# A change to a kernel

A Trainium2 kernel in raw Bass. Each change is traced through the code before it is run; then its result is given, and at the end why.

## The inputs

From the reference program:

~~~python
D_MODEL = 1024
BATCH = 1
SEQ = 1024
DEPTH = 1
DEC_BATCH = 8
DEC_SEQ = 16
PAST_LEN = 512
CHUNK = 64
QUERY_BLOCK = CHUNK
N_HEADS = 8
HEAD_DIM = 64
ATT_WIDTH = N_HEADS * HEAD_DIM
N_IDX_HEADS = 8
IDX_DIM = 64
MAX_TOPK = 256
D_RNN = D_MODEL
N_RNN_BLOCKS = 8
RNN_BLOCK = D_RNN // N_RNN_BLOCKS
CONV_WIDTH = 4
LRU_C = 8.0
N_GROUPS = 4
EXPERTS_PER_GROUP = 4
N_EXPERTS = N_GROUPS * EXPERTS_PER_GROUP
TOP_K_EXPERTS = 2
D_EXPERT = 256
ROPE_THETA = 10000.0
LN_EPS = 1e-5
DN_ALPHA = (2.0 * DEPTH) ** 0.25
DN_BETA = (8.0 * DEPTH) ** -0.25
SPLITS = (ATT_WIDTH, ATT_WIDTH, ATT_WIDTH, N_IDX_HEADS * IDX_DIM, IDX_DIM, N_IDX_HEADS,
          D_RNN, D_RNN, D_MODEL, D_MODEL)
D_IN_PROJ = int(sum(SPLITS))
SPLIT_POINTS = tuple(int(v) for v in np.cumsum(SPLITS)[:-1])
kernel_name = 'hybrid_dsa_rglru_hmoe_stream'
~~~

The reference program's inputs, by name, type and shape:

~~~text
x_prompt: float32 [1, 1024, 1024]
x_sample: float32 [8, 16, 1024]
cache_k: float32 [1, 8, 512, 8, 64]
cache_v: float32 [1, 8, 512, 8, 64]
cache_k_idx: float32 [1, 8, 512, 64]
state_conv: float32 [1, 8, 3, 1024]
state_h: float32 [1, 8, 1024]
w_in: float32 [1, 1024, 6216]
conv_w: float32 [1, 4, 1024]
conv_b: float32 [1, 1024]
w_rg_a: float32 [1, 8, 128, 128]
b_rg_a: float32 [1, 1024]
w_rg_x: float32 [1, 8, 128, 128]
b_rg_x: float32 [1, 1024]
lru_lambda: float32 [1, 1024]
w_branch_attn: float32 [1, 512, 1024]
w_branch_rnn: float32 [1, 1024, 1024]
w_out: float32 [1, 1024, 1024]
ln1_g: float32 [1, 1024]
ln1_b: float32 [1, 1024]
w_router_group: float32 [1, 1024, 4]
b_router_group: float32 [1, 4]
w_router_expert: float32 [1, 1024, 16]
b_router_expert: float32 [1, 16]
w_gate_up: float32 [1, 16, 1024, 512]
w_down: float32 [1, 16, 256, 1024]
ln2_g: float32 [1, 1024]
ln2_b: float32 [1, 1024]
~~~

## The kernel

This version passes the check below. Parts that the changes do not touch are left out, as marked.

~~~python
import numpy as np
import concourse.bass as bass
from concourse import mybir
D = 1024
KB = D // 128
PROMPT, BATCH_S, SEQ_S, PAST = 1024, 8, 16, 512
TP = PROMPT // 128
TOK = PROMPT + BATCH_S * SEQ_S
TT = TOK // 128
H, HD = 8, 64
CHUNK = 64
LS = PAST + SEQ_S
LK = PAST + 128
NSEL_P, NSEL_S = 256, LS // 4
RB, RC = 3, TOK // 3
E, DE = 16, 256
MS = 192
MR = MS // 2
MT_MAX = TOK // MS
GB, DB = 3, 3
ALPHA = 2.0 ** 0.25
EPS = 1e-5
BIG = 1e30
COL = dict(q=0, k=512, v=1024, qi=1536, ki=2048, xr=2120, gr=3144, ga=4168, gb=5192)
ZIN = 6216
CHUNKS = [("qi", 1536, 256), ("qi", 1792, 256), ("kw", 2048, 72), ("q", 0, 256), ("q", 256, 256),
          ("k", 512, 256), ("k", 768, 256), ("v", 1024, 256), ("v", 1280, 256)]
NCH = len(CHUNKS)
NV = 40
def host_constants():
    half = HD // 2
    freqs = (np.float32(10000.0) ** (-np.arange(half, dtype=np.float32) / np.float32(half))).astype(np.float32)
    pos = np.concatenate([np.arange(PROMPT), PAST + np.tile(np.arange(SEQ_S), BATCH_S)]).astype(np.float32)
# ... lines 34 to 42 left out
    misc = np.concatenate([ident, same_q, of_batch, np.tile(prio[None], (128, 1)), eps], axis=1)
# ... lines 44 to 46 left out
def build(nc, I, O):
    f32, f32r, bf16, i32 = mybir.dt.float32, mybir.dt.float32r, mybir.dt.bfloat16, mybir.dt.int32
    ALU, ACT, AX = mybir.AluOpType, mybir.ActivationFunctionType, mybir.AxisListType
    def sb(name, shape, at, dt=f32):
        return nc.alloc_sbuf_tensor_at(name, shape, dt, offset=at)
    sem_names = {}
    def sem(name):
        sem_names[name] = nc.alloc_semaphore(name)
        return sem_names[name]
    def wait(eng, s, v):
        if not isinstance(v, int) or v > 0:
            eng.wait_ge(s, v)
    A0 = 16512
    at = [A0]
    def small(name, shape, dt=f32, size=4):
        n = size
        for s in shape[1:]:
            n *= s
        t = sb(name, shape, at[0], dt)
        at[0] += (n + 31) // 32 * 32
        return t
    ROPE = small("rope", [128, TT, 128])
    MISC = small("misc", [128, 128 + 128 + 8 + 20 + 1])
    IDB = small("ident_bf16", [128, 128], bf16, 2)
    RBM = small("same_query_of_batch_bf16", [128, BATCH_S, 128], bf16, 2)
    JUNK = sb("compare_out", [128, 1024], at[0] - 2048, bf16)
    VEC = small("channel_vectors", [128, KB, NV])
    HB = small("half_gate_biases", [128, KB, 2])
    SPV = small("lru_rate", [128, KB, 8])
    WI = small("index_head_weights", [128, TT, H])
    RBIAS = small("router_bias", [128, 20])
    THR = small("threshold_bits", [128, 7], i32)
    CAND = small("candidate_bits", [128, 7], i32)
    KEEP = small("kept_bits", [128, 7], i32)
    CNT = small("counts", [128, 7])
    MX = small("row_max", [128, 8 * H + BATCH_S])
    NMX = small("minus_row_max", [128, 8 * H + BATCH_S])
    SUMS = small("row_sum", [128, 8 * H + BATCH_S])
    RSUM = small("inverse_row_sum", [128, 8 * H + BATCH_S])
    RTT = small("rope_tmp", [128, 256])
    A1 = at[0]
    IDENT = MISC[:, 0:128]
    SAMEQ = MISC[:, 128:256]
    OFB = MISC[:, 256:264]
    PRIO = MISC[:, 264:284]
# ... lines 92 to 98 left out
    END = 229344
    XH = sb("x_hi", [128, KB, TOK], XHo, f32r)
    XL = sb("x_lo", [128, KB, TOK], XLo, f32r)
    XIN = sb("x_in", [128, 3, D], R2)
    QT = sb("q_T", [128, 4, TOK], R2)
    KT = sb("k_T", [128, 4, TOK], R2 + 18432)
    QIT = sb("qi_T", [128, 4, TOK], R3)
    V = sb("v", [128, TT, 512], R3)
    KIT = sb("ki_T", [128, TOK], R4)
    QDB = sb("q_sample_pairs", [128, BATCH_S, 4, 32], R4)
# ... lines 109 to 113 left out
    SC = sb("scores", [128, o + LK], R5)
    BDEC = sb("mask_sample_bf16", [128, LK], R5 + 4 * (o + LK), bf16)
    B01 = sb("mask_tiles_0_1", [128, 256], R5 + 4 * (o + LK) + 2 * LK)
    WRAW = sb("w_raw", [128, 2, 4, 256], R6)
    WH = sb("w_hi", [128, 2, KB, 256], R6 + 8192, f32r)
    WL = sb("w_lo", [128, 2, KB, 256], R6 + 8192 + 16384, f32r)
    Z = sb("z", [128, 2, 256], R6 + 40960)
    ROT = sb("roped", [128, 2, 256], R6 + 43008)
    assert R6 + 45056 <= END, (R6 + 45056, END)
    b = R2
    RL = sb("relu_dots", [128, 4, 512], b)
    QDI = sb("qi_sample", [64, BATCH_S, H, SEQ_S], b + 8192)
    WQ = sb("w_query", [128, BATCH_S, 128], b + 12288)
    KIC = sb("ki_cache", [128, 2, 4, 64], b + 16384)
    KDI = sb("ki_cache_T", [64, 2, 512], b + 18432)
    RLD = sb("relu_dots_sample", [128, LK], b + 22528)
    QSEL = sb("wi_spread", [128, 128], b + 32256)
    WCOL = sb("wi_column", [128, BATCH_S], b + 25088)
    VIN = sb("vectors_in", [128, D], b + 25600)
    VTMP = sb("vec_tmp", [128, 10, KB], b + 30720)
    OWN = sb("own_new_keys", [128, 2, 128], b + 31232)
    AH = sb("attn_hi", [128, 4, TOK], R6, f32r)
    AL = sb("attn_lo", [128, 4, TOK], R2, f32r)
    P = sb("p", [128, 2, 1024], R6 + 18432)
    PT = sb("p_T", [128, 2, 1024], R6 + 18432 + 8192)
    ON = sb("attn_out", [128, 2, 512], R6 + 18432 + 16384)
    KC = sb("k_cache", [128, 4, 512], R2 + 36864)
    VC = sb("v_cache", [128, 2, 4, 512], R6 + 18432)
    KTD = sb("k_cache_T", [128, 4, 512], R2 + 36864 + 8192 - 0)
    PD = sb("p_sample", [128, LK], R6 + 18432 + 16384)
    PTD = sb("p_sample_T", [128, 5, 128], R6 + 18432 + 16384 + 2560)
    assert R6 + 18432 + 16384 + 5120 <= END
    RING = END - 12288 - 32
    RRAW = sb("ring_raw", [128, 2, 4, 128], RING)
    RHI = sb("ring_hi", [128, 2, 4, 128], RING + 4096, f32r)
    RLO = sb("ring_lo", [128, 2, 4, 128], RING + 8192, f32r)
    MERG = sb("merged", [128, KB, TOK], R2 + 18432)
    SG = sb("sigmoid", [128, TOK], A0)
    M2 = R2 + 18432 + 36864
    RNN = sb("rnn", [128, KB, TOK], M2)
    RNL = sb("rnn_lo", [128, KB, TOK], M2, f32r)
    W0 = M2 + 36864
    XP = sb("conv_in", [128, 3 + PROMPT + BATCH_S * 19], W0)
    ACC = sb("conv_acc", [128, 3 + PROMPT + BATCH_S * 19], W0 + 4736)
    TI = sb("gate_i", [128, TOK], W0 + 2 * 4736)
    SQ = sb("a_squared", [128, TOK], W0 + 2 * 4736 + 4608)
    assert W0 + 2 * 4736 + 2 * 4608 <= RING, (W0 + 2 * 4736 + 2 * 4608, RING)
    WRG = sb("w_rg", [128, 2, 128], W0 + 2 * 4736 + 2 * 4608)
    OUTC = sb("conv_and_h_out", [128, KB, 36], A1 - 1152)
    OUTR = sb("conv_and_h_rows", [36, D], R2 + 4608)
    XC = sb("conv_out", [128, TOK], R2)
    TA = sb("gate_a", [128, TOK], R2 + 4608)
    AA = sb("decay", [128, TOK], R2 + 9216)
    HH = sb("hidden", [128, TOK], R2 + 13824)
    RNH0 = sb("rnn_hi_0", [128, 4, TOK], R2, f32r)
    RNH1 = sb("rnn_hi_1", [128, 4, TOK], W0, f32r)
    MH = sb("merged_hi", [128, KB, TOK], XHo, f32r)
    ML = sb("merged_lo", [128, KB, TOK], R2 + 18432, f32r)
    YACC = sb("y", [128, TT, D], XLo)
    MT = sb("mix_T", [128, TOK], R2)
    X1T = sb("x1_T", [128, KB, TOK], R2 + 18432)
    LGT = sb("logits_T", [20, TOK], R2 + 8704)
    LNP = sb("ln_params", [128, 4, D], M2)
    C0 = M2 + 16384
    RLG = sb("router", [128, KB, 20], C0)
    LG = sb("logits", [128, TT, 20], C0 + 640)
# ... lines 180 to 182 left out
    BEFORE = sb("earlier_tokens", [128, 128], A0)
    ONES = sb("ones", [128, 128], A0 + 512)
    ST = sb("ln_stats", [128, TT, 54], A0 + 1024)
    SLOTF = sb("slot_f32", [128, 2, TT], A0 + 2976)
    SLOT = sb("slot", [128, 2, TT], A0 + 3072, i32)
    EOFF = sb("expert_offset", [128, 2, E], A0 + 3168)
    NMAXF = sb("largest_expert_f32", [128, 1], A0 + 3296)
    NMAX = sb("largest_expert", [128, 1], A0 + 3328, i32)
    M3 = C0 + 9216
    WG = [sb(f"w_gate_up_{i}", [128, KB, 2 * DE], a) for i, a in enumerate((M3, XHo, XHo + 16384))]
    WD = [sb(f"w_down_{i}", [128, 2, D], M3 + 16384 + 8192 * i) for i in range(DB)]
    assert M3 + 16384 + 8192 * DB <= END
    XG = sb("expert_rows", [MR, 2, 2, D], R2)
    XGT = sb("expert_rows_T", [128, 2, KB, MS], R2 + 18432)
    YE = sb("expert_out", [MR, 2, 2, D], R2 + 30720)
    HE = sb("expert_hidden", [128, 2, 2, MS], R2 + 47104)
    SE = sb("expert_silu", [128, 2, 2, MS], R2 + 50176)
    assert R2 + 50176 + 3072 <= M2
    ZERO = sb("zeros", [MR, D], W0 + 2 * 4736 + 4608)
    YG = sb("gathered_expert_out", [128, 4, 2, D], XHo)
    XS = nc.dram_tensor("x1_by_expert", (E * TOK, D), f32, kind="Internal").ap()
    YS = nc.dram_tensor("y_by_expert", (E * TOK, D), f32, kind="Internal").ap()
    XS_1, YS_1 = [a[0:E * MS, :].rearrange("(e h p) d -> e p h d", e=E, h=2) for a in (XS, YS)]
    XS_N, YS_N = [a[E * MS:, :].rearrange("(e j h p) d -> e j p h d", e=E, j=MT_MAX - 1, h=2) for a in (XS, YS)]
    WG_D = I["w_gate_up"].rearrange("e (k p) n -> e p k n", p=128)
    WD_D = I["w_down"].rearrange("e (k p) n -> e p k n", p=128)
    PS = nc.alloc_psum_tensor("psum", [128, 8, 512], f32)
# ... lines 210 to 219 left out
    s_ddot = sem("ddot")
    s_dexp = sem("dexp")
    s_dmax = sem("dmax")
    s_dot = sem("dot")
# ... lines 224 to 235 left out
    s_kdi = sem("kdi")
# ... lines 237 to 274 left out
    s_setup = sem("setup")
    s_sp = sem("sp")
# ... lines 277 to 280 left out
    s_vc = [sem(f"vc{i}") for i in range(2)]
    s_vec = sem("vec")
    s_vout = sem("vout")
    s_vps = sem("vps")
    s_wcol = sem("wcol")
    s_wl = sem("wl")
    s_wraw = [sem(f"wraw{i}") for i in range(2)]
    s_wrg = sem("wrg")
    s_x1 = sem("x1")
    s_xc = sem("xc")
    s_xh = sem("x_hi_ready")
    s_xin = [sem(f"xin{i}") for i in range(3)]
    s_xl = sem("x_lo_ready")
# ... lines 294 to 297 left out
    s_za = sem("za")
    s_zev = sem("zev")
    s_zt = sem("zt")
    s_ztev = sem("ztev")
# ... lines 302 to 338 left out
    s_ost = sem("overflow_out_stored")
    def w_cols(w, k0, nk, c0):
        return w.rearrange("(k p) n -> p k n", p=128)[:, k0:k0 + nk, c0:c0 + 128]
    pieces = []
# ... lines 343 to 357 left out
    NPIECE = len(pieces)
# ... lines 359 to 368 left out
    def bank_of(i, c):
        return PS[:, 3 * (i % 2) + c, 0:RC]
    def storing(gi):
        return CHUNKS[gi // TT][0] in ("k", "kw")
    def stores_before(gi, parity):
        return len([x for x in range(gi) if storing(x) and x % 2 == parity])
    def turned(gi):
        return len([x for x in range(gi + 1) if CHUNKS[x // TT][0] != "v"])
    NG = TT * NCH
    NTURN = turned(NG - 1)
    B_GI = 3 * TT
    UNITS = [(t, k0, min(512, 128 * (t + 1) - k0)) for t in range(2, TP) for k0 in range(0, 128 * (t + 1), 512)]
    DOTS = [(t, k0, n, h) for (t, k0, n) in UNITS for h in range(H)]
    ND = len(DOTS)
    XT0 = 2 * TT
    reader = {"ga": "act", "ba": "dve", "xr": "act", "gr": "act", "gb": "act", "br": "dve", "mx": "act"}
    def piece_done(p):
        i = max(i for i, b in enumerate(blocks) if b[2] <= p)
        if p == blocks[i][2] + blocks[i][3] - 1:
            return s_set, 3 * (i + 1)
        return s_rused, len([1 for _, _, p0, n in blocks for q in range(p0, p0 + n - 1) if q <= p])
    def reads_until(i, eng):
        return len([b for b in blocks[:i + 1] if reader[b[0]] == eng])
    def mm3(out, ah, al, bh, bl, first, last):
        nc.tensor.matmul(out, ah, bh, start=first, stop=False)
        nc.tensor.matmul(out, al, bh, start=False, stop=False)
        return nc.tensor.matmul(out, ah, bl, start=False, stop=last)
    def wk(name):
        return I["w_in"].rearrange("(k p) n -> p k n", p=128)
    def x_rows(t):
        return I["x_prompt"][128 * t:128 * t + 128, :] if t < TP else I["x_sample"]
    def overflowing(eng):
        return eng.value_load(NMAX[0:1, 0:1], min_val=0, max_val=TOK) > MS
    def route(dve, v, link):
        def bc(x, n):
            return x.unsqueeze(2).broadcast_to([128, TT, n])
        def first_max(x, mx, tmp, tm, hot, prio, n):
            link(v.tensor_reduce(mx, x, AX.X, ALU.max))
            link(v.tensor_tensor(tmp, x, bc(mx, n), ALU.is_equal))
            link(v.tensor_tensor(tmp, tmp, prio.unsqueeze(1).broadcast_to([128, TT, n]), ALU.mult))
            link(v.tensor_reduce(tm, tmp, AX.X, ALU.max))
            link(v.tensor_tensor(hot, tmp, bc(tm, n), ALU.is_equal))
        lg, le = LG[:, :, 0:4], LG[:, :, 4:20]
        first_max(lg, G1[:, 0, :], G4[:, 3, :, :], G1[:, 1, :], G4[:, 0, :, :], PRIO[:, 16:20], 4)
        v.tensor_tensor(G4[:, 1, :, :], lg, bc(G1[:, 0, :], 4), ALU.subtract).then_inc(s_rdif, 1)
        dve.wait_ge(s_rtx, 1)
        link(v.tensor_reduce(G1[:, 2, :], G4[:, 2, :, :], AX.X, ALU.add))
# ... lines 416 to 424 left out
        first_max(lm, G1[:, 8, :], G16[:, 3, :, :], G1[:, 7, :], G16[:, 4, :, :], PRIO[:, 0:16], 16)
        v.tensor_tensor(G1[:, 4, :], G1[:, 8, :], G1[:, 6, :], ALU.subtract).then_inc(s_rdif, 1)
        dve.wait_ge(s_rtx, 2)
        link(v.tensor_scalar(G1[:, 9, :], G1[:, 5, :], 1.0, None, ALU.add))
# ... lines 429 to 431 left out
        hot, before = (G16[:, 2, :, :], G16[:, 4, :, :]), G16[:, 6, :, :]
# ... lines 433 to 450 left out
    with nc.Block() as block:
        @block.sync
        def _(sp):
            sp.dma_start(MISC[:, :], I["c_misc"]).then_inc(s_misc, 16)
            rows = [("conv_w", 4), ("conv_b", 1), ("b_rg_a", 1), ("b_rg_x", 1),
                    ("lru_lambda", 1), ("state_conv", 24), ("state_h", 8)]
            for t in range(TT):
                wait(sp, s_xps, 2 * (t - 2))
                sp.dma_start(XIN[:, t % 3, :], x_rows(t)).then_inc(s_xin[t % 3], 16)
                if t == 2:
                    r = 0
                    for name, n in rows:
                        sp.dma_start(VIN[r:r + n, :], I[name]).then_inc(s_const, 16)
                        r += n
                    sp.dma_start(ROPE[:, :, :], I["c_rope"]).then_inc(s_const, 16)
                    sp.dma_start(RBIAS[:, 0:4], I["b_router_group"].broadcast_to([128, 4])).then_inc(s_const, 16)
                    sp.dma_start(RBIAS[:, 4:20], I["b_router_expert"].broadcast_to([128, 16])).then_inc(s_const, 16)
            def load_chunk(c):
                for half in range(2):
                    wait(sp, s_wl, 2 * (c - 1) + half + 1)
                    c0, w = CHUNKS[c][1:]
                    sp.dma_start(WRAW[:, half, :, 0:w],
                                 I["w_in"].rearrange("(k p) n -> p k n", p=128)[:, 4 * half:4 * half + 4, c0:c0 + w]
                                 ).then_inc(s_wraw[half], 16)
            load_chunk(0)
            load_chunk(1)
            for c, (name, c0, w) in enumerate(CHUNKS):
                if c >= 1 and c + 1 < NCH:
                    load_chunk(c + 1)
                if name == "kw":
                    sp.wait_ge(s_xl, XT0)
# ... lines 482 to 484 left out
                for t in range(TT):
                    gi = TT * c + t
                    if storing(gi):
# ... lines 488 to 491 left out
                        else:
                            dst = O["new_k_idx_prompt"][128 * t:128 * t + 128, :] if t < TP else O["new_k_idx_sample"]
                        sp.dma_start(dst, ROT[:, gi % 2, 0:(256 if name == "k" else 64)]).then_inc(s_kout[gi % 2], 16)
                if c == 3:
                    for b_ in range(2, BATCH_S):
# ... lines 497 to 502 left out
            for t in range(TT):
                sp.wait_ge(s_zev, TT * (NCH - 1) + t + 1)
                dst = O["new_v_prompt"][128 * t:128 * t + 128, :] if t < TP else O["new_v_sample"]
                sp.dma_start(dst, V[:, t, :]).then_inc(s_vout, 16)
            sp.wait_ge(s_vout, 16 * TT)
            sp.wait_ge(s_ot, TP)
# ... lines 509 to 599 left out
        def _(pool):
            g = nc.gpsimd
            step = [0]
            def link(ins):
                step[0] += 1
                ins.then_inc(s_pool, 1)
                pool.wait_ge(s_pool, step[0])
            def split_chunk(c):
                w = CHUNKS[c][2]
                for half in range(2):
                    pool.wait_ge(s_wraw[half], 16 * (c + 1))
                    wait(pool, s_za, TT * (c - 1))
                    ks = slice(4 * half, 4 * half + 4)
                    link(g.tensor_copy(WH[:, c % 2, ks, 0:w], WRAW[:, half, :, 0:w]))
                    g.tensor_tensor(WL[:, c % 2, ks, 0:w], WRAW[:, half, :, 0:w],
                                    WH[:, c % 2, ks, 0:w].bitcast(f32), ALU.subtract).then_inc(s_wl, 1)
            split_chunk(0)
            pool.wait_ge(s_xl, XT0)
            g.memset(WQ[:, :, :], 0.0).then_inc(s_setup, 1)
            for c, (name, c0, w) in enumerate(CHUNKS):
                if c + 1 < NCH:
                    split_chunk(c + 1)
                if name == "v":
                    continue
                nh = 1 if name == "kw" else 4
                for t in range(TT):
                    gi = TT * c + t
                    s = gi % 2
                    if gi == 0:
                        pool.wait_ge(s_const, 16 * 10)
                    pool.wait_ge(s_zev, gi + 1)
                    wait(pool, s_rot, gi)
                    wait(pool, s_zt, gi - 1)
                    if stores_before(gi, s):
                        pool.wait_ge(s_kout[s], 16 * stores_before(gi, s))
                    z = Z[:, s, 0:64 * nh].rearrange("p (h d) -> p h d", h=nh)
                    r = ROT[:, s, 0:64 * nh].rearrange("p (h d) -> p h d", h=nh)
# ... lines 637 to 645 left out
                    else:
                        g.tensor_tensor(r, r, tmp, ALU.add).then_inc(s_rot, 1)
            pool.wait_ge(s_dav, BATCH_S)
            g.memset(ZERO[:, :], 0.0).then_inc(s_zero, 1)
            for p_ in range(NPIECE):
                pool.wait_ge(s_rraw[p_ % 2], 16 * (p_ // 2 + 1))
                if p_ >= 2:
                    pool.wait_ge(*piece_done(p_ - 2))
                link(g.tensor_copy(RHI[:, p_ % 2, :, :], RRAW[:, p_ % 2, :, :]))
                g.tensor_tensor(RLO[:, p_ % 2, :, :], RRAW[:, p_ % 2, :, :],
                                RHI[:, p_ % 2, :, :].bitcast(f32), ALU.subtract).then_inc(s_rlo, 1)
            pool.wait_ge(s_slot, 1)
            with pool.If(overflowing(pool)):
                pool.wait_ge(s_st, 16 * 4)
                g.memset(XG[:, 0, 0, :], 0.0).then_inc(s_oz, 1)
                pool.wait_ge(s_of, 16 * E * (MT_MAX - 1) * 2)
            pool.wait_ge(s_fill, 16 * 2 * E)
            for t in range(TT):
                for c in range(2):
                    g.indirect_dma_start(XS, bass.IndirectOffsetOnAxis(SLOT[:, c, t:t + 1], 0), YACC[:, t, :], None
                                         ).then_inc(s_scat, 16)
            for i in range(2):
                pool.wait_ge(s_yst[i], 16 * (E // 2))
            def gather(ys):
                for t in range(TT):
                    wait(pool, s_comb, t - 3)
                    for c in range(2):
                        g.indirect_dma_start(YG[:, t % 4, c, :], None, ys,
                                             bass.IndirectOffsetOnAxis(SLOT[:, c, t:t + 1], 0)).then_inc(s_yg[t % 4], 16)
# ... lines 675 to 677 left out
            with pool.If(n_max > MS):
                pool.wait_ge(s_ost, 16 * E * (MT_MAX - 1))
                gather(YS)
        @block.tensor
        def _(pe):
# ... lines 683 to 698 left out
            pe.wait_ge(s_xl, XT0)
            pe.wait_ge(s_vec, 1)
            def transpose_group(gi):
                j = turned(gi)
                pe.wait_ge(s_rot, gi + 1)
                wait(pe, s_ztev, j - 2)
                for k in range(1 if CHUNKS[gi // TT][0] == "kw" else 2):
                    last = tr(PS[:, 4 + (j - 1) % 2, 128 * k:128 * k + 128], ROT[:, gi % 2, 128 * k:128 * k + 128], IDENT)
                last.then_inc(s_zt, 1)
            def indexer():
                pe.wait_ge(s_ztev, turned(B_GI - 1))
                for d, (t, k0, n, h) in enumerate(DOTS):
                    hp, r = h // 2, 64 * (h % 2)
                    wait(pe, s_relu, d - 3)
                    mm(PS[:, 4 + d % 4, 0:n], QIT[r:r + 64, hp, 128 * t:128 * t + 128],
                       KIT[r:r + 64, k0:k0 + n], start=True, stop=True).then_inc(s_dot, 1)
                pe.wait_ge(s_relu, ND)
                pe.wait_ge(s_wcol, 1)
                mm(PS[:, 4, 0:BATCH_S], QSEL[:, :], OFB, start=True, stop=True).then_inc(s_dps, 1)
                pe.wait_ge(s_wcol, 2)
                for b_ in range(BATCH_S):
                    pe.wait_ge(s_kic[b_ % 2], 16 * (b_ // 2 + 1))
                    wait(pe, s_kdi, b_)
                    for j in range(4):
                        last = tr(PS[0:64, 5, 128 * j:128 * j + 128], KIC[:, b_ % 2, j, :], IDENT)
                    last.then_inc(s_kit, 1)
                    pe.wait_ge(s_kdi, b_ + 1)
                    wait(pe, s_rld, b_)
                    q = QDI[:, b_, :, :].rearrange("d h q -> d (h q)")
                    mm(PS[:, 6, :], q, KDI[:, b_ % 2, :], start=True, stop=True)
                    mm(PS[:, 7, 0:128], q, KIT[0:64, PROMPT:TOK], start=True, stop=True).then_inc(s_ddot, 1)
                    pe.wait_ge(s_rld, b_ + 1)
                    mm(PS[:, 2, :], WQ[:, b_, :], RLD[:, 0:512], start=b_ == 0, stop=b_ == BATCH_S - 1)
                    mm(PS[:, 3, 0:128], WQ[:, b_, :], RLD[:, 512:LK], start=b_ == 0,
                       stop=b_ == BATCH_S - 1).then_inc(s_dacc, 1)
                pe.wait_ge(s_dsc, 1)
            for c, (name, c0, w) in enumerate(CHUNKS):
                pe.wait_ge(s_wl, 2 * (c + 1))
                for t in range(TT):
                    gi = TT * c + t
                    if gi == B_GI:
                        for g2 in (gi - 2, gi - 1):
                            transpose_group(g2)
                        indexer()
                    wait(pe, s_zev, gi - 3)
                    ts = slice(128 * t, 128 * t + 128)
                    for k in range(KB):
                        last = mm3(PS[:, gi % 4, 0:w], XH[:, k, ts], XL[:, k, ts], WH[:, c % 2, k, 0:w],
                                   WL[:, c % 2, k, 0:w], k == 0, k == KB - 1)
                    last.then_inc(s_za, 1)
                    if gi >= 2 and CHUNKS[(gi - 2) // TT][0] != "v" and not B_GI <= gi < B_GI + 2:
                        transpose_group(gi - 2)
            pe.wait_ge(s_ztev, NTURN)
            pe.wait_ge(s_zev, NG)
            for i in range(TP * H + 3):
# ... lines 754 to 790 left out
            for b_ in range(BATCH_S):
                pe.wait_ge(s_kc, 16 * (b_ + 1))
                for hp in range(4):
                    wait(pe, s_kctev, 4 * b_ + hp - 1)
                    for j in range(4):
                        last = tr(PS[:, 4 + hp % 2, 128 * j:128 * j + 128], KC[:, j, 128 * hp:128 * hp + 128], IDENT)
# ... lines 797 to 824 left out
            for i, (kind, n, p0, np_) in enumerate(blocks):
# ... lines 826 to 858 left out
                if kind == "gr":
                    pe.wait_ge(s_xc, n + 1)
                    pe.wait_ge(s_wrg, 32 * (n + 1))
                    for gt in range(2):
                        for c in range(RB):
                            j = 6 * n + 3 * gt + c
                            wait(pe, s_gate, j - 1)
                            mm(PS[:, 6 + j % 2, 0:RC], WRG[:, gt, :], XC[:, RC * c:RC * c + RC],
                               start=True, stop=True).then_inc(s_rg, 1)
                if kind == "mx":
                    for t in range(TT):
# ... lines 870 to 883 left out
            def router(c):
                pe.wait_ge(s_x1t, 6 * (c + 1))
                wait(pe, s_lgt, c - 1)
                for k in range(KB):
                    last = mm(PS[0:20, 4 + c % 2, 0:RC], RLG[:, k, :], X1T[:, k, RC * c:RC * c + RC],
                              start=k == 0, stop=k == KB - 1)
                last.then_inc(s_lgp, 1)
# ... lines 891 to 909 left out
            mm(PS[:, 5, 0:TT * E], ONES[:, :], G16[:, 6, :, :].rearrange("p t e -> p (t e)"), start=False, stop=True)
            mm(PS[:, 5, TT * E:TT * E + E], ONES[:, :], G16[:, 7, 0, :], start=True, stop=True).then_inc(s_pos, 1)
            def turn(e):
                pe.wait_ge(s_xgl[e % 2], 16 * (e // 2 + 1))
                for s in range(4):
                    wait(pe, s_xgt, 4 * e + s - 1)
                    for k in range(2):
                        for h in range(2):
                            c = MS * k + MR * h
                            last = tr(PS[:, 4 + s % 2, c:c + MR],
                                      XG[:, e % 2, h, 128 * (2 * s + k):128 * (2 * s + k) + 128], IDENT[0:MR, 0:MR])
                    last.then_inc(s_xt, 1)
            def gate_up(wg, xgt, bank):
                for m in range(4):
                    for k in range(KB):
                        last = mm(PS[:, bank + m // 2, MS * (m % 2):MS * (m % 2) + MS], wg[:, k, 128 * m:128 * m + 128],
                                  xgt[:, k, :], start=k == 0, stop=k == KB - 1)
                    yield m, last
# ... lines 928 to 971 left out
        def _(act):
            a_ = nc.scalar.activation
            step = [0]
            def link(ins):
                step[0] += 1
                ins.then_inc(s_act, 1)
                act.wait_ge(s_act, step[0])
            for i in range(XT0):
                act.wait_ge(s_xps, i + 1)
                t, hf = divmod(i, 2)
                a_(XH[:, 4 * hf:4 * hf + 4, 128 * t:128 * t + 128],
                   PS[:, i % 4, :].rearrange("p (k n) -> p k n", k=4), ACT.Copy).then_inc(s_xh, 1)
            act.wait_ge(s_vec, 1)
            lam = VEC[:, :, 7]
            link(a_(VTMP[:, 0, :], lam, ACT.Abs))
# ... lines 987 to 989 left out
            def store_turned(gi):
                c, t = divmod(gi, TT)
                name, c0, _ = CHUNKS[c]
                j = turned(gi)
                act.wait_ge(s_zt, j)
                ps = PS[:, 4 + (j - 1) % 2, :]
                ts = slice(128 * t, 128 * t + 128)
                if name == "kw":
                    a_(KIT[:, ts], ps[:, 0:128], ACT.Copy).then_inc(s_ztev, 1)
                    return
                hp0 = (c0 - COL[name]) // 128
                if t < TP or name == "k":
                    dst = {"q": QT, "k": KT, "qi": QIT}[name]
                    a_(dst[:, hp0:hp0 + 2, ts], ps[:, 0:256].rearrange("p (k n) -> p k n", k=2), ACT.Copy).then_inc(s_ztev, 1)
                    return
                for hp in range(2):
                    for r in range(2):
                        src = ps[64 * r:64 * r + 64, 128 * hp:128 * hp + 128].rearrange("p (b q) -> p b q", q=SEQ_S)
                        if name == "qi":
                            dst = QDI[:, :, 2 * (hp0 + hp) + r, :]
                        else:
                            dst = QDB[64 * r:64 * r + 64, :, hp0 + hp, SEQ_S * r:SEQ_S * r + SEQ_S]
                        last = a_(dst, src, ACT.Copy)
                last.then_inc(s_ztev, 1)
            def indexer():
                for d, (t, k0, n, h) in enumerate(DOTS):
                    act.wait_ge(s_dot, d + 1)
                    wait(act, s_sc, d - 3)
                    a_(RL[:, d % 4, 0:n], PS[:, 4 + d % 4, 0:n], ACT.Relu, scale=HD ** -0.5).then_inc(s_relu, 1)
                for b_ in range(BATCH_S):
                    act.wait_ge(s_kit, b_ + 1)
                    wait(act, s_ddot, b_ - 1)
                    a_(KDI[:, b_ % 2, :], PS[0:64, 5, :], ACT.Copy).then_inc(s_kdi, 1)
                    act.wait_ge(s_ddot, b_ + 1)
                    wait(act, s_dacc, b_)
                    a_(RLD[:, :], PS[:, 6:8, :].rearrange("p a b -> p (a b)")[:, 0:LK], ACT.Relu,
                       scale=HD ** -0.5).then_inc(s_rld, 1)
            act.wait_ge(s_xl, XT0)
            for gi in range(NG + 2):
                if gi == B_GI:
                    store_turned(gi - 2)
                    store_turned(gi - 1)
                    indexer()
                if gi < NG:
                    c, t = divmod(gi, TT)
                    name, c0, w = CHUNKS[c]
                    act.wait_ge(s_za, gi + 1)
                    ps = PS[:, gi % 4, :]
                    if name == "v":
                        if c == NCH - 2 and t == 0:
                            act.wait_ge(s_dacc, BATCH_S)
                        a_(V[:, t, c0 - COL["v"]:c0 - COL["v"] + 256], ps[:, 0:256], ACT.Copy).then_inc(s_zev, 1)
                    else:
                        wait(act, s_rot, gi - 1)
                        if name == "kw":
                            a_(WI[:, t, :], ps[:, 64:72], ACT.Copy, scale=H ** -0.5)
                            a_(Z[:, gi % 2, 0:64], ps[:, 0:64], ACT.Copy).then_inc(s_zev, 1)
                        else:
                            a_(Z[:, gi % 2, :], ps[:, 0:256], ACT.Copy).then_inc(s_zev, 1)
                if gi == B_GI:
                    act.wait_ge(s_sc, ND)
# ... lines 1051 to 1057 left out
            for i in range(TP * H + 3):
# ... lines 1059 to 1066 left out
                if 1 <= i <= TP * H and (i - 1) % 2 == 0:
# ... lines 1068 to 1070 left out
                    wait(act, s_av, a - 1)
                    a_(PT[:, 0, 0:n], PS[:, 4:6, :].rearrange("p a b -> p (a b)")[:, 0:n], ACT.Copy).then_inc(s_ptev[0], 1)
                if i % H == 2 and i > H:
                    t = i // H - 1
                    act.wait_ge(s_ot, t + 1)
                    a_(AH[:, :, 128 * t:128 * t + 128], PS[:, 7, :].rearrange("p (k n) -> p k n", k=4),
                       ACT.Copy).then_inc(s_ah, 1)
            for b_ in range(BATCH_S):
                for hp in range(4):
                    act.wait_ge(s_kct, 4 * b_ + hp + 1)
                    if hp == 0:
                        wait(act, s_dqk, b_)
                    a_(KTD[:, hp, :], PS[:, 4 + hp % 2, :], ACT.Copy).then_inc(s_kctev, 1)
                a = TP * H + b_
                act.wait_ge(s_dmax, b_ + 1)
# ... lines 1086 to 1091 left out
                a_(PTD[:, :, :], PS[:, 2:4, :].rearrange("p a b -> p (a b)")[:, 0:LK].rearrange("p (k n) -> p k n", k=5),
                   ACT.Copy).then_inc(s_dptev, 1)
                act.wait_ge(s_dav, b_ + 1)
                for r in range(2):
# ... lines 1096 to 1101 left out
            for i, (kind, n, p0, np_) in enumerate(blocks):
                if reader[kind] == "act":
                    for c in range(RB):
# ... lines 1105 to 1107 left out
                        if kind in ("ga", "gb"):
                            if c == 0:
                                wait(act, s_vblk, n if kind == "ga" else KB + n)
                            last = a_(SG[:, cs], ps, ACT.Sigmoid)
                        elif kind == "gr":
# ... lines 1113 to 1141 left out
                if kind == "gr":
# ... lines 1143 to 1159 left out
                    if n == KB - 1:
                        for k in range(KB):
# ... lines 1162 to 1164 left out
                            dst = (RNH0 if k < 4 else RNH1)[:, k % 4, :]
                            a_(dst, RNN[:, k, :], ACT.Copy).then_inc(s_rh, 1)
                if kind == "gb" and n == KB - 1:
                    for k in range(KB):
                        act.wait_ge(s_vblk, 2 * KB - (KB - 1 - k))
                        if k == 0:
                            act.wait_ge(s_set, 3 * i + 3)
                        a_(MH[:, k, :], MERG[:, k, :], ACT.Copy).then_inc(s_mhi, 1)
                if kind == "mx" and n == KB - 1:
                    act.wait_ge(s_oc, 1)
                    for hf in range(2):
                        a_(OUTR[:, 512 * hf:512 * hf + 512], PS[0:36, 6 + hf, :], ACT.Copy).then_inc(s_or, 1)
                    act.wait_ge(s_var, 1)
                    a_(ST[:, :, 50:51], ST[:, :, 49:50], ACT.Sqrt, bias=MISC[:, 284:285]).then_inc(s_std, 1)
            def store_logits(c):
                act.wait_ge(s_lgp, c + 1)
                a_(LGT[:, RC * c:RC * c + RC], PS[0:20, 4 + c % 2, 0:RC], ACT.Copy).then_inc(s_lgt, 1)
            for j in range(2 * TT):
                t, hf = divmod(j, 2)
                act.wait_ge(s_x1p, j + 1)
                a_(X1T[:, 4 * hf:4 * hf + 4, 128 * t:128 * t + 128],
                   PS[:, j % 4, :].rearrange("p (k n) -> p k n", k=4), ACT.Copy).then_inc(s_x1t, 1)
                if j in (9, 15):
                    store_logits(j // 6 - 1)
# ... lines 1189 to 1194 left out
            def store_turned_rows(e):
                for s in range(4):
                    act.wait_ge(s_xt, 4 * e + s + 1)
                    if s == 0:
                        wait(act, s_gu, e - 1)
                    a_(XGT[:, e % 2, 2 * s:2 * s + 2, :], PS[:, 4 + s % 2, 0:2 * MS].rearrange("p (k n) -> p k n", k=2),
                       ACT.Copy).then_inc(s_xgt, 1)
            store_turned_rows(0)
            for e in range(E):
# ... lines 1204 to 1209 left out
                if e < TT:
                    if e == 0:
                        act.wait_ge(s_scat, 16 * 2 * TT)
                    a_(YACC[:, e, :], YACC[:, e, :], ACT.Copy, scale=ALPHA).then_inc(s_alpha, 1)
            with act.If(overflowing(act)):
                with act.Fori(0, E * (MT_MAX - 1)) as tile:
# ... lines 1216 to 1226 left out
        def _(dve):
            v = nc.vector
            step = [0]
            def link(ins):
                step[0] += 1
                ins.then_inc(s_dve, 1)
                dve.wait_ge(s_dve, step[0])
            for i in range(XT0):
# ... lines 1235 to 1237 left out
                v.tensor_tensor(XL[:, ks, ts], PS[:, i % 4, :].rearrange("p (k n) -> p k n", k=4),
                                XH[:, ks, ts].bitcast(f32), ALU.subtract).then_inc(s_xl, 1)
            dve.wait_ge(s_vps, 1)
            v.tensor_copy(VEC[:, :, :], PS[:, 4, 0:KB * NV].rearrange("p (k n) -> p k n", k=KB)).then_inc(s_vec, 1)
            dve.wait_ge(s_vec, 1)
            v.tensor_scalar(HB[:, :, :], VEC[:, :, 5:7], 0.5, None, ALU.mult)
            T_ = lambda j: VTMP[:, j, :]
# ... lines 1245 to 1258 left out
            v.tensor_scalar(SPV[:, :, 0], T_(6), -4.0, None, ALU.mult)
            v.tensor_scalar(SPV[:, :, 1], T_(6), 4.0, None, ALU.mult)
            link(v.tensor_copy(IDB[:, :], IDENT))
            v.memset(B01[64:128, :], 0.0)
            v.memset(B01[0:64, 0:192], 0.0)
            v.memset(B01[0:64, 192:256], -BIG)
            for d, (t, k0, n, h) in enumerate(DOTS):
                dve.wait_ge(s_relu, d + 1)
                if d == 0:
                    dve.wait_ge(s_zev, B_GI)
                sc = SC[:, SOFF[t] + k0:SOFF[t] + k0 + n]
                if h == 0:
                    v.tensor_scalar(sc, RL[:, d % 4, 0:n], WI[:, t, 0:1], None, ALU.mult).then_inc(s_sc, 1)
                else:
                    dve.wait_ge(s_sc, d)
                    v.scalar_tensor_tensor(sc, RL[:, d % 4, 0:n], WI[:, t, h:h + 1], sc, ALU.mult, ALU.add).then_inc(s_sc, 1)
            dve.wait_ge(s_sc, ND)
# ... lines 1276 to 1278 left out
            v.tensor_tensor(QSEL[:, :].rearrange("p (h q) -> p h q", h=H), SAMEQ.rearrange("p (h q) -> p h q", h=H),
                            WI[:, TP, :].unsqueeze(2).broadcast_to([128, H, SEQ_S]), ALU.mult).then_inc(s_wcol, 1)
            dve.wait_ge(s_dps, 1)
            link(v.tensor_copy(WCOL[:, :], PS[:, 4, 0:BATCH_S]))
            dve.wait_ge(s_setup, 1)
            for b_ in range(BATCH_S):
                cs = slice(SEQ_S * b_, SEQ_S * b_ + SEQ_S)
# ... lines 1286 to 1299 left out
            def count():
                for j, (t, o_, n, c0_) in enumerate(tiles):
                    link(v.tensor_scalar(JUNK[:, 0:n], SC[:, o_:o_ + n], CAND[:, j:j + 1].bitcast(f32), c0_, ALU.is_ge,
                                         ALU.add, accum_out=CNT[:, j:j + 1]))
# ... lines 1304 to 1325 left out
            for i in range(TP * H + 3):
# ... lines 1327 to 1351 left out
                if i % H == 2 and i > H:
                    t = i // H - 1
                    dve.wait_ge(s_ah, t + 1)
                    v.tensor_tensor(AL[:, :, 128 * t:128 * t + 128], PS[:, 7, :].rearrange("p (k n) -> p k n", k=4),
                                    AH[:, :, 128 * t:128 * t + 128].bitcast(f32), ALU.subtract).then_inc(s_al, 1)
            for b_ in range(BATCH_S):
                a = TP * H + b_
# ... lines 1359 to 1370 left out
            for i, (kind, n, p0, np_) in enumerate(blocks):
# ... lines 1372 to 1379 left out
                if kind == "br":
# ... lines 1381 to 1388 left out
                    if n == KB - 1:
                        for k in range(KB):
                            dve.wait_ge(s_mhi, k + 1)
                            v.tensor_tensor(ML[:, k, :], MERG[:, k, :], MH[:, k, :].bitcast(f32), ALU.subtract).then_inc(s_msp, 1)
                if kind == "ba" and n == KB - 1:
                    v.memset(XP[:, 0:3], 0.0).then_inc(s_xp0, 1)
# ... lines 1395 to 1434 left out
                    def block_stats(j):
                        n_, t_ = divmod(j, TT)
                        dve.wait_ge(s_mix, j + 1)
                        return v.bn_stats(ST[:, t_, 6 * n_:6 * n_ + 6], YACC[:, t_, 128 * n_:128 * n_ + 128])
# ... lines 1439 to 1506 left out
_DEPTH_FREE = {
# ... lines 1508 to 1514 left out
_OUTPUTS = [
# ... lines 1516 to 1522 left out
def kernel(**inputs):
# ... lines 1524 to 1526 left out
    arrays, I, O = {}, {}, {}
    data = {k: np.ascontiguousarray(np.asarray(inputs[k]).reshape(s)) for k, s in _DEPTH_FREE.items()}
    data.update(host_constants())
    for name, a in data.items():
        arrays["in_" + name] = a
        I[name] = nc.dram_tensor("in_" + name, a.shape, mybir.dt.from_np(a.dtype), kind="ExternalInput").ap()
    for name, shape, _ in _OUTPUTS:
        O[name] = nc.dram_tensor("out_" + name, shape, mybir.dt.float32, kind="ExternalOutput").ap()
# ... lines 1535 to 1538 left out
~~~

## The check

Each version is built for the chip and then run in the instruction-level simulator with its race detector on. The run must end, and the outputs must be finite and agree with the reference within bounds. A version can fail by a data race, a semaphore race, a deadlock, NaN or inf, wrong values, a read of memory that it has not written, or a refusal by the build. The simulator fills memory that was never written with NaN and refuses most reads of bytes that still belong to an earlier tile.

## Change 1, to the kernel above

~~~diff
--- before.py
+++ after.py
@@ -122,14 +122,15 @@
     assert R6 + 45056 <= END, (R6 + 45056, END)
     b = R2
     RL = sb("relu_dots", [128, 4, 512], b)
-    QDI = sb("qi_sample", [64, BATCH_S, H, SEQ_S], b + 8192)
+    QDI = sb("qi_sample", [128, BATCH_S, H, SEQ_S], b + 8192)
     WQ = sb("w_query", [128, BATCH_S, 128], b + 12288)
     KIC = sb("ki_cache", [128, 2, 4, 64], b + 16384)
-    KDI = sb("ki_cache_T", [64, 2, 512], b + 18432)
+    KDI = sb("ki_cache_T", [128, 2, 512], b + 18432)
     RLD = sb("relu_dots_sample", [128, LK], b + 22528)
     QSEL = sb("wi_spread", [128, 128], b + 32256)
     WCOL = sb("wi_column", [128, BATCH_S], b + 25088)
     VIN = sb("vectors_in", [128, D], b + 25600)
+    KIZ = sb("ki_T_below", [128, TOK], b + 25600)
     VTMP = sb("vec_tmp", [128, 10, KB], b + 30720)
     OWN = sb("own_new_keys", [128, 2, 128], b + 31232)
     AH = sb("attn_hi", [128, 4, TOK], R6, f32r)
@@ -284,6 +285,7 @@
     s_vps = sem("vps")
     s_wcol = sem("wcol")
     s_wl = sem("wl")
+    s_wh = sem("wh")
     s_wraw = [sem(f"wraw{i}") for i in range(2)]
     s_wrg = sem("wrg")
     s_x1 = sem("x1")
@@ -381,6 +383,7 @@
     DOTS = [(t, k0, n, h) for (t, k0, n) in UNITS for h in range(H)]
     ND = len(DOTS)
     XT0 = 2 * TT
+    DVE_SPLITS = 4
     reader = {"ga": "act", "ba": "dve", "xr": "act", "gr": "act", "gb": "act", "br": "dve", "mx": "act"}
     def piece_done(p):
         i = max(i for i, b in enumerate(blocks) if b[2] <= p)
@@ -454,10 +457,18 @@
             sp.dma_start(MISC[:, :], I["c_misc"]).then_inc(s_misc, 16)
             rows = [("conv_w", 4), ("conv_b", 1), ("b_rg_a", 1), ("b_rg_x", 1),
                     ("lru_lambda", 1), ("state_conv", 24), ("state_h", 8)]
+            def load_chunk(c):
+                for half in range(2):
+                    wait(sp, s_wl, 2 * (c - 1) + half + 1)
+                    c0, w = CHUNKS[c][1:]
+                    sp.dma_start(WRAW[:, half, :, 0:w],
+                                 I["w_in"].rearrange("(k p) n -> p k n", p=128)[:, 4 * half:4 * half + 4, c0:c0 + w]
+                                 ).then_inc(s_wraw[half], 16)
             for t in range(TT):
                 wait(sp, s_xps, 2 * (t - 2))
                 sp.dma_start(XIN[:, t % 3, :], x_rows(t)).then_inc(s_xin[t % 3], 16)
                 if t == 2:
+                    load_chunk(0)
                     r = 0
                     for name, n in rows:
                         sp.dma_start(VIN[r:r + n, :], I[name]).then_inc(s_const, 16)
@@ -465,14 +476,6 @@
                     sp.dma_start(ROPE[:, :, :], I["c_rope"]).then_inc(s_const, 16)
                     sp.dma_start(RBIAS[:, 0:4], I["b_router_group"].broadcast_to([128, 4])).then_inc(s_const, 16)
                     sp.dma_start(RBIAS[:, 4:20], I["b_router_expert"].broadcast_to([128, 16])).then_inc(s_const, 16)
-            def load_chunk(c):
-                for half in range(2):
-                    wait(sp, s_wl, 2 * (c - 1) + half + 1)
-                    c0, w = CHUNKS[c][1:]
-                    sp.dma_start(WRAW[:, half, :, 0:w],
-                                 I["w_in"].rearrange("(k p) n -> p k n", p=128)[:, 4 * half:4 * half + 4, c0:c0 + w]
-                                 ).then_inc(s_wraw[half], 16)
-            load_chunk(0)
             load_chunk(1)
             for c, (name, c0, w) in enumerate(CHUNKS):
                 if c >= 1 and c + 1 < NCH:
@@ -604,25 +607,24 @@
                 step[0] += 1
                 ins.then_inc(s_pool, 1)
                 pool.wait_ge(s_pool, step[0])
-            def split_chunk(c):
+            def low_chunk(c, half):
                 w = CHUNKS[c][2]
-                for half in range(2):
-                    pool.wait_ge(s_wraw[half], 16 * (c + 1))
-                    wait(pool, s_za, TT * (c - 1))
-                    ks = slice(4 * half, 4 * half + 4)
-                    link(g.tensor_copy(WH[:, c % 2, ks, 0:w], WRAW[:, half, :, 0:w]))
-                    g.tensor_tensor(WL[:, c % 2, ks, 0:w], WRAW[:, half, :, 0:w],
-                                    WH[:, c % 2, ks, 0:w].bitcast(f32), ALU.subtract).then_inc(s_wl, 1)
-            split_chunk(0)
+                pool.wait_ge(s_wh, 2 * c + half + 1)
+                ks = slice(4 * half, 4 * half + 4)
+                g.tensor_tensor(WL[:, c % 2, ks, 0:w], WRAW[:, half, :, 0:w],
+                                WH[:, c % 2, ks, 0:w].bitcast(f32), ALU.subtract).then_inc(s_wl, 1)
             pool.wait_ge(s_xl, XT0)
+            pool.wait_ge(s_vec, 1)
+            for half in (QDI[64:128, :, :, :], KDI[64:128, :, :], KIT[64:128, :], KIZ[0:64, :]):
+                link(g.memset(half, 0.0))
             g.memset(WQ[:, :, :], 0.0).then_inc(s_setup, 1)
             for c, (name, c0, w) in enumerate(CHUNKS):
-                if c + 1 < NCH:
-                    split_chunk(c + 1)
-                if name == "v":
-                    continue
                 nh = 1 if name == "kw" else 4
                 for t in range(TT):
+                    if DVE_SPLITS <= c + 1 < NCH and t in (1, 4):
+                        low_chunk(c + 1, t // 4)
+                    if name == "v":
+                        continue
                     gi = TT * c + t
                     s = gi % 2
                     if gi == 0:
@@ -707,11 +709,11 @@
                 last.then_inc(s_zt, 1)
             def indexer():
                 pe.wait_ge(s_ztev, turned(B_GI - 1))
+                pe.wait_ge(s_setup, 1)
                 for d, (t, k0, n, h) in enumerate(DOTS):
-                    hp, r = h // 2, 64 * (h % 2)
                     wait(pe, s_relu, d - 3)
-                    mm(PS[:, 4 + d % 4, 0:n], QIT[r:r + 64, hp, 128 * t:128 * t + 128],
-                       KIT[r:r + 64, k0:k0 + n], start=True, stop=True).then_inc(s_dot, 1)
+                    mm(PS[:, 4 + d % 4, 0:n], QIT[:, h // 2, 128 * t:128 * t + 128],
+                       (KIZ if h % 2 else KIT)[:, k0:k0 + n], start=True, stop=True).then_inc(s_dot, 1)
                 pe.wait_ge(s_relu, ND)
                 pe.wait_ge(s_wcol, 1)
                 mm(PS[:, 4, 0:BATCH_S], QSEL[:, :], OFB, start=True, stop=True).then_inc(s_dps, 1)
@@ -726,20 +728,21 @@
                     wait(pe, s_rld, b_)
                     q = QDI[:, b_, :, :].rearrange("d h q -> d (h q)")
                     mm(PS[:, 6, :], q, KDI[:, b_ % 2, :], start=True, stop=True)
-                    mm(PS[:, 7, 0:128], q, KIT[0:64, PROMPT:TOK], start=True, stop=True).then_inc(s_ddot, 1)
+                    mm(PS[:, 7, 0:128], q, KIT[:, PROMPT:TOK], start=True, stop=True).then_inc(s_ddot, 1)
                     pe.wait_ge(s_rld, b_ + 1)
                     mm(PS[:, 2, :], WQ[:, b_, :], RLD[:, 0:512], start=b_ == 0, stop=b_ == BATCH_S - 1)
                     mm(PS[:, 3, 0:128], WQ[:, b_, :], RLD[:, 512:LK], start=b_ == 0,
                        stop=b_ == BATCH_S - 1).then_inc(s_dacc, 1)
                 pe.wait_ge(s_dsc, 1)
             for c, (name, c0, w) in enumerate(CHUNKS):
-                pe.wait_ge(s_wl, 2 * (c + 1))
                 for t in range(TT):
                     gi = TT * c + t
                     if gi == B_GI:
                         for g2 in (gi - 2, gi - 1):
                             transpose_group(g2)
                         indexer()
+                    if t == 0:
+                        pe.wait_ge(s_wl, 2 * (c + 1))
                     wait(pe, s_zev, gi - 3)
                     ts = slice(128 * t, 128 * t + 128)
                     for k in range(KB):
@@ -976,7 +979,14 @@
                 step[0] += 1
                 ins.then_inc(s_act, 1)
                 act.wait_ge(s_act, step[0])
+            def high_chunk(c, half):
+                w, ks = CHUNKS[c][2], slice(4 * half, 4 * half + 4)
+                act.wait_ge(s_wraw[half], 16 * (c + 1))
+                wait(act, s_za, TT * (c - 1))
+                a_(WH[:, c % 2, ks, 0:w], WRAW[:, half, :, 0:w], ACT.Copy).then_inc(s_wh, 1)
             for i in range(XT0):
+                if i in (8, 12):
+                    high_chunk(0, (i - 8) // 4)
                 act.wait_ge(s_xps, i + 1)
                 t, hf = divmod(i, 2)
                 a_(XH[:, 4 * hf:4 * hf + 4, 128 * t:128 * t + 128],
@@ -995,7 +1005,8 @@
                 ps = PS[:, 4 + (j - 1) % 2, :]
                 ts = slice(128 * t, 128 * t + 128)
                 if name == "kw":
-                    a_(KIT[:, ts], ps[:, 0:128], ACT.Copy).then_inc(s_ztev, 1)
+                    a_(KIT[0:64, ts], ps[0:64, 0:128], ACT.Copy)
+                    a_(KIZ[64:128, ts], ps[64:128, 0:128], ACT.Copy).then_inc(s_ztev, 1)
                     return
                 hp0 = (c0 - COL[name]) // 128
                 if t < TP or name == "k":
@@ -1006,7 +1017,7 @@
                     for r in range(2):
                         src = ps[64 * r:64 * r + 64, 128 * hp:128 * hp + 128].rearrange("p (b q) -> p b q", q=SEQ_S)
                         if name == "qi":
-                            dst = QDI[:, :, 2 * (hp0 + hp) + r, :]
+                            dst = QDI[0:64, :, 2 * (hp0 + hp) + r, :]
                         else:
                             dst = QDB[64 * r:64 * r + 64, :, hp0 + hp, SEQ_S * r:SEQ_S * r + SEQ_S]
                         last = a_(dst, src, ACT.Copy)
@@ -1019,7 +1030,7 @@
                 for b_ in range(BATCH_S):
                     act.wait_ge(s_kit, b_ + 1)
                     wait(act, s_ddot, b_ - 1)
-                    a_(KDI[:, b_ % 2, :], PS[0:64, 5, :], ACT.Copy).then_inc(s_kdi, 1)
+                    a_(KDI[0:64, b_ % 2, :], PS[0:64, 5, :], ACT.Copy).then_inc(s_kdi, 1)
                     act.wait_ge(s_ddot, b_ + 1)
                     wait(act, s_dacc, b_)
                     a_(RLD[:, :], PS[:, 6:8, :].rearrange("p a b -> p (a b)")[:, 0:LK], ACT.Relu,
@@ -1033,6 +1044,8 @@
                 if gi < NG:
                     c, t = divmod(gi, TT)
                     name, c0, w = CHUNKS[c]
+                    if t in (0, 3) and c + 1 < NCH:
+                        high_chunk(c + 1, t // 3)
                     act.wait_ge(s_za, gi + 1)
                     ps = PS[:, gi % 4, :]
                     if name == "v":
@@ -1262,10 +1275,21 @@
             v.memset(B01[64:128, :], 0.0)
             v.memset(B01[0:64, 0:192], 0.0)
             v.memset(B01[0:64, 192:256], -BIG)
+            def low_chunk(c):
+                w = CHUNKS[c][2]
+                for half in range(2):
+                    ks = slice(4 * half, 4 * half + 4)
+                    dve.wait_ge(s_wh, 2 * c + half + 1)
+                    v.tensor_tensor(WL[:, c % 2, ks, 0:w], WRAW[:, half, :, 0:w], WH[:, c % 2, ks, 0:w].bitcast(f32),
+                                    ALU.subtract).then_inc(s_wl, 1)
+            for c in range(DVE_SPLITS - 1):
+                low_chunk(c)
             for d, (t, k0, n, h) in enumerate(DOTS):
                 dve.wait_ge(s_relu, d + 1)
                 if d == 0:
                     dve.wait_ge(s_zev, B_GI)
+                if d == 8:
+                    low_chunk(DVE_SPLITS - 1)
                 sc = SC[:, SOFF[t] + k0:SOFF[t] + k0 + n]
                 if h == 0:
                     v.tensor_scalar(sc, RL[:, d % 4, 0:n], WI[:, t, 0:1], None, ALU.mult).then_inc(s_sc, 1)
~~~

### Trace

1. Hunks in order.
 - Buffers: QDI and KDI grow from 64 to 128 partitions; KIZ is added at R2+25600.
 - Semaphore `s_wh` is new. `DVE_SPLITS = 4`.
 - SP: `load_chunk` is defined earlier, and chunk 0 loads at x tile t == 2.
 - Pool: it loses the WH copies, splits WL only for chunks 4 to 8, gains four memsets and an `s_vec` wait.
 - PE: full 128-row index matmuls using KIT/KIZ, an `s_setup` wait, and the `s_wl` wait moved behind the indexer.
 - ACT: `high_chunk` writes WH; the kw turn is divided between KIT and KIZ; QDI and KDI writes are limited to 0:64.
 - DVE: WL for chunks 0 to 2 before DOTS, chunk 3 at d == 8.

2. Bytes from R2. KIZ is 1152*4 = 4608 bytes, 25600 to 30208. WCOL ends at 25120, VTMP starts at 30720, OWN at 31232. Only VIN (25600 to 29696) lies under it in this phase. QDI, 8192 to 12288, lies on XIN's third slot. KDI is 18432 to 22528, between KIC and RLD. QT and KT also cover these bytes, but are written for q and k chunks, which start at gi 27 and 45.

3. Can the memsets destroy VIN or XIN? Pool first waits `s_xl` at 18, reached when all x tiles have gone through PSUM, so XIN has been read. Then `pool.wait_ge(s_vec, 1)`: VEC is copied from the turned VIN after `s_vps`. ACT also waits `s_vec` before any KIZ write. Both overlaps are closed by those waits.

4. Are all 128 rows written before PE reads them?
 - KIT has 0:64 from ACT and 64:128 from memset; KIZ is the reverse.
 - ACT issues `a_(KIT[0:64, ts], ...)` without an increment, then the KIZ copy with `s_ztev`. The Trainium skill's PSUM page states that ScalarE is strict FIFO and that engine-attached updates fire on completion, so the second covers the first.
 - The memsets are each linked, then WQ's memset raises `s_setup`, on which PE waits before dot 0.
 - QDI 64:128 and KDI 64:128 are covered by the same wait. ACT writes only 0:64 of either, so no row has two writers.

5. Are the dots right? Head h = 2hp + r has its queries in rows 64r of `QIT[:, h // 2]`. For h = 0, KIT supplies keys in 0:64 and zeros below. For h = 1, KIZ supplies zeros in 0:64 and keys in 64:128. The old code read KIT[64:128] as keys, so the turned kw tile holds the keys in both halves. QIT for t = 2 to 7 is written in all rows, so zero never meets NaN. The sample product adds zero times zero. Values hold.

6. WRAW, one buffer per half. Load c waits `s_wl` at 2(c-1)+half+1, raised by the low split of the same half of c-1. That split waited `s_wh` at 2(c-1)+half+1, so ACT's read is finished too. For chunk 0 the thresholds are -1 and 0, and `wait` skips them.

7. WH and WL slots. `high_chunk(c)` waits `s_za` at 9(c-1), the end of chunk c-2, the last user of slot c % 2. Chunk 3: 18. Chunk 8: 63. The low split has lost its own `s_za` wait, but `s_wh` carries it, since ACT met that wait before writing.

8. Early deadlock? ACT high(0) at i = 8 and 12 needs only chunk 0's DMAs, which need no compute. DVE low(0) then raises `s_wl` to 2, releasing load(1). ACT high(1) is at gi 0 and 3, high(2) at 9 and 12, high(3) at 18 and 21. DVE low(0..2) follows them, with no printed DVE duty in between. PE's wait of 2 for chunk 0 is met by DVE after VEC setup, which depends on no chunk beyond chunk 0's DMAs.

9. Around gi 27. PE runs the indexer before waiting `s_wl` at 8. DVE reaches d = 8 with `s_wh` already 8, because ACT issued high(3) before its indexer. `s_wl` becomes 8, so SP leaves load(4), which stands behind its index-cache loads of the kw chunk. DVE does not need PE's main loop, so no cycle. If PE still waited for 8 ahead of the indexer, d = 8 would never come; the move `if t == 0` after `indexer()` avoids it.

10. Middle and last trips. ACT at gi 27 does high(4,0), `s_wh` = 9; Pool at c = 3, t = 1 does low. ACT at gi 30 does high(4,1), needing for its preceding tile `s_rot` at 28; Pool has work through gi 30 before its t = 4 wait, so it supplies that. For c = 6, load(7) follows the stores of chunk 5, whose last is gi 53. Pool's rotation of 53 needs `s_zev` 54 and `s_zt` 52, and ACT has issued gi 53 and turned tiles through 51 before it asks for load(7) at gi 54. In v, Pool runs low(8) at c = 7, t = 1 and 4 ahead of `continue`. At c = 8 nothing is requested. `s_wl` ends at 18.

11. Two engines raise `s_wl`: can Pool's ninth precede DVE's eighth? Pool waits `s_wh` at 9, issued by ACT after its indexer. That indexer waits `s_sc` up to ND-4, increments which DVE makes after low(3) at d = 8. The Vector queue is strict FIFO, so 7 and 8 are past. Waits of 7 and 8 can therefore only be met by DVE.

12. Does the Pool's single `s_setup` inc still serve DVE? It follows WQ's memset as before. Are new operands legal? Pool touches SBUF only; ACT's KIT, KIZ and KDI copies stay in their partition range at starts 0 and 64; ACT writing f32r is also how XH is made.

13. Later reuse: KT over KDI and KIZ is written from gi 45; by then ACT has passed `s_ddot` and `s_dot` counts covering PE's reads. QDB over KIT comes at gi 35, likewise after them. The zero fill of QDB is in lines left out and the diff does not alter it.

14. Weighing: no fault follows from the printed lines. The riskiest new access is DVE's low(3) inside DOTS with a shared `s_wl`, closed by PE's moved wait and by ACT's `s_sc` waits ahead of high(4,0). KIZ over VIN is next, closed by `s_vec`. The forecast is a pass.

Verdict before the run: it passes the check (chance of passing: 84 in 100).

### Result

The version passed the check.

## Why change 1 passed

A near version deadlocked:

~~~text
DeadlockException: Deadlock detected!
simulate(): machine quiescent with 15 timeline(s) still parked — deadlock:
  Core 0: ACT waits for PE, PE waits for PL, PL waits for ACT.
  The program has branches, so an instruction said to be still to come may never run.
  Core 0: ACT is stuck at I-12149 (Activation, kernel.py:1008): zt (Sem199) is 25 and must be >= 26. PE I-3112 (Matmult, ker
~~~

From that version to this one (the hunks that bear on the fault; 2 others are left out):

~~~diff
--- before.py
+++ after.py
@@ -608,11 +608,10 @@
                 ins.then_inc(s_pool, 1)
                 pool.wait_ge(s_pool, step[0])
-            def low_chunk(c):
+            def low_chunk(c, half):
                 w = CHUNKS[c][2]
-                for half in range(2):
-                    pool.wait_ge(s_wh, 2 * c + half + 1)
-                    ks = slice(4 * half, 4 * half + 4)
-                    g.tensor_tensor(WL[:, c % 2, ks, 0:w], WRAW[:, half, :, 0:w],
-                                    WH[:, c % 2, ks, 0:w].bitcast(f32), ALU.subtract).then_inc(s_wl, 1)
+                pool.wait_ge(s_wh, 2 * c + half + 1)
+                ks = slice(4 * half, 4 * half + 4)
+                g.tensor_tensor(WL[:, c % 2, ks, 0:w], WRAW[:, half, :, 0:w],
+                                WH[:, c % 2, ks, 0:w].bitcast(f32), ALU.subtract).then_inc(s_wl, 1)
             pool.wait_ge(s_xl, XT0)
             pool.wait_ge(s_vec, 1)
@@ -621,10 +620,10 @@
             g.memset(WQ[:, :, :], 0.0).then_inc(s_setup, 1)
             for c, (name, c0, w) in enumerate(CHUNKS):
-                if DVE_SPLITS <= c + 1 < NCH:
-                    low_chunk(c + 1)
-                if name == "v":
-                    continue
                 nh = 1 if name == "kw" else 4
                 for t in range(TT):
+                    if DVE_SPLITS <= c + 1 < NCH and t in (1, 4):
+                        low_chunk(c + 1, t // 4)
+                    if name == "v":
+                        continue
                     gi = TT * c + t
                     s = gi % 2
@@ -737,5 +736,4 @@
                 pe.wait_ge(s_dsc, 1)
             for c, (name, c0, w) in enumerate(CHUNKS):
-                pe.wait_ge(s_wl, 2 * (c + 1))
                 for t in range(TT):
                     gi = TT * c + t
@@ -744,4 +742,6 @@
                             transpose_group(g2)
                         indexer()
+                    if t == 0:
+                        pe.wait_ge(s_wl, 2 * (c + 1))
                     wait(pe, s_zev, gi - 3)
                     ts = slice(128 * t, 128 * t + 128)
~~~

The easiest place to break is the start of chunk 3, gi 27. DVE computes chunk 3's low half only inside the indexer: `if d == 8: low_chunk(DVE_SPLITS - 1)`. Reaching it needs `s_relu` at 9, which needs PE's dots. PE must therefore enter `indexer()` with `s_wl` at 6, and the wait for 8 must follow. `if t == 0: pe.wait_ge(s_wl, 2 * (c + 1))` after `indexer()` does that.

The near version waited at the top of the chunk. PE had transposed gi 24 (`zt` 25) and stopped before gi 25. ACT, in `store_turned(25)`, needs 26, as printed. Pool stood, likely, in `low_chunk(4)` on `s_wh` 9, which ACT raises only after its indexer. The message names Pool as what PE waits for, likely because Pool also raises `s_wl`; by the code, DVE owes the two missing increments.

Pool's old order held a second cycle, not run: both halves of chunk 4 before rotating gi 27. It would need `s_wh` 10, raised at gi 30, while ACT at gi 29 needs `s_rot` 28 and would have 27. Taking the halves at t = 1 and 4 lets Pool rotate through gi 30 first.

The deciding rule, from the code and the deadlock message, is that no wait may precede the work on which its increment depends.

The trace in hindsight. The forecast was right. Step 9 decided it: it predicted that a wait for 8 ahead of the indexer would keep d = 8 from coming, and the near run stopped there. Step 10 covers Pool's per-half order with the right counts, `s_rot` 28 and rotation through gi 30. Step 5's keys in both halves, step 8's absence of other DVE duty, step 9's index-cache loads and step 13's zero fill rested partly on left-out lines. The pass settles in the simulator the zero rows, KIZ over VIN and the two engines raising `s_wl`; it settles nothing about the chip.

To carry over. When work moves to another engine and is placed inside a phase, check that every engine feeding that phase can reach it without the moved work's own increment. When one engine produces halves between tiles, check that the consumer does not demand both before it serves those tiles.
